# A change to a kernel

A Trainium2 kernel in raw Bass. Each change is traced through the code before it is run; then its result is given, and at the end why.

## The inputs

From the reference program:

~~~python
D_MODEL = 1024
BATCH = 1
SEQ = 512
DEPTH = 2
N_EVEN = (DEPTH + 1) // 2
N_ODD = DEPTH // 2
D_FF = 2816
RMS_EPS = 1e-6
ROPE_THETA = 10000.0
GLA_HEADS = 4
GLA_DK = 64
GLA_DV = 128
GLA_GATE_RANK = 16
GLA_GATE_TAU = 16.0
GLA_CHUNK = 64
POOL_WINDOWS = (2, 4, 8, 16)
POOL_GROUPS = 4
POOL_GROUP_DIM = 128
POOL_DIM = POOL_GROUPS * POOL_GROUP_DIM
ATT_HEADS = 8
ATT_KV_HEADS = 2
ATT_HEAD_DIM = 128
IDX_HEADS = 4
IDX_DIM = 64
TOPK_MAX = 256
Q_BLOCK = 128
EVEN_SIZES = (GLA_HEADS * GLA_DK, GLA_HEADS * GLA_DK, GLA_HEADS * GLA_DV, GLA_HEADS * GLA_DV, GLA_GATE_RANK, POOL_DIM)
EVEN_IN = sum(EVEN_SIZES)
EVEN_SPLITS = tuple(int(s) for s in np.cumsum(EVEN_SIZES)[:-1])
EVEN_MIX = GLA_HEADS * GLA_DV + POOL_DIM
ODD_SIZES = (ATT_HEADS * ATT_HEAD_DIM, ATT_KV_HEADS * ATT_HEAD_DIM, ATT_KV_HEADS * ATT_HEAD_DIM, IDX_HEADS * IDX_DIM, IDX_DIM, IDX_HEADS)
ODD_IN = sum(ODD_SIZES)
ODD_SPLITS = tuple(int(s) for s in np.cumsum(ODD_SIZES)[:-1])
CHUNK = 64
def setup_inputs(seed=0):
    out = dict(first_inputs(seed))
    for name, value in second_inputs(seed + 1).items():
        if name != "x":
            out[name + "_2"] = value
    return out
def setup_inputs(seed=0):
    import zlib
    import numpy as np
    out = dict(_drawn_inputs(seed))
    spreads = {}
    factors = {'ffn1_norm': 3.213,
     'ffn2_norm': 4.175,
     'gla_out_norm': 14.901,
     'pool_scale': 10.645,
     'final_norm': 2.782,
     'ada_b_2': 3.18,
     'a_norm_w_2': 3.113,
     'b_qn_w_2': 8.0,
     'b_kn_w_2': 8.0}
    for name, (base, spread) in spreads.items():
        noise = np.random.default_rng([zlib.crc32(name.encode()), seed]).standard_normal(out[name].shape)
        drawn = base * np.exp(spread * noise) if base else spread * noise
        out[name] = __import__('jax').numpy.asarray(drawn.astype(out[name].dtype))
    for name, factor in factors.items():
        out[name] = (out[name] * factor).astype(out[name].dtype)
    return out
~~~

## The kernel

This version passes the check below. Parts that the changes do not touch are left out, as marked.

~~~python
from contextlib import ExitStack
import concourse.bass as bass
from concourse import mybir
ALU = mybir.AluOpType
ACT = mybir.ActivationFunctionType
AX = mybir.AxisListType
F32 = mybir.dt.float32
F32R = mybir.dt.float32r
I32 = mybir.dt.int32
P = 128
T = 512
D = 1024
# ... lines 13 to 31 left out
FOX_HEADS, FOX_DH = 16, 64
INV_BLOCK = 16
INV_PART = 64
RAW, SPLIT, BANKS = 4, 4, 4
# ... lines 36 to 66 left out
class Steps:
    def __init__(self, sem, names, lead=0):
        self.sem, self.names, self.n, self.lead = sem, list(names), len(names), lead
        self.at = {name: k + 1 + lead for k, name in enumerate(self.names)}
        assert len(self.at) == self.n
        self.next = 0
    def done(self, name):
        assert self.names[self.next % self.n] == name, (name, self.names[self.next % self.n])
        self.next += 1
        return self.sem, 1
    def after(self, name, turn=0):
        return self.sem, turn * self.n + self.at[name]
    def turns_before(self, turn):
        return self.sem, turn * self.n + self.lead
# ... lines 81 to 84 left out
def first_and_second_block(nc, a, out):
    with ExitStack() as ctx:
        def sem(name):
            return ctx.enter_context(nc.semaphore(name))
# ... lines 89 to 108 left out
        sq = [tile(f"sq{k}", 46 + k) for k in range(2)]
# ... lines 110 to 116 left out
        ident, ones, ones64 = sb("ident", P), sb("ones", P), sb("ones64", P)
# ... lines 118 to 129 left out
        eps_c, half_pi, nfox_b, dt_b, neg_a, eps2_c, eps_qk = (small[:, k:k + 1] for k in range(7))
# ... lines 131 to 145 left out
        bank = [ctx.enter_context(nc.psum_tensor(f"bank{k}", [P, T], F32)) for k in range(8)]
# ... lines 147 to 150 left out
        block_done = sem("block_done")
        tile_free = sem("tile_free")
# ... lines 153 to 170 left out
        both_added, three_added, low_added, all_added = (sem(f"{n}_added") for n in ("both", "three", "low", "all"))
# ... lines 172 to 298 left out
        def down_act(act, b0, kts, after, begun=0):
# ... lines 300 to 316 left out
        def down_dve(dve, b0, t0, kts, scale, after=None, begun=0, behind=None):
# ... lines 318 to 443 left out
            def after(k):
                fold_hi(act, gain, k, ready, count0)
                square_act(act, r, k, ready, count0)
            return after
        def fold_dve(dve, gain, run, ready, count0):
            def after(k):
                dve.wait_ge(ready, count0 + k)
                dve.wait_ge(x_hi_done, KT * run + k + 1)
                x = slice(k * T, k * T + T)
                dve.scalar_tensor_tensor(x_lo[:, x], hres[:, x], gain[:, k:k + 1], x_hi[:, x].bitcast(F32),
                                         ALU.mult, ALU.subtract).then_inc(x_ready, 1)
# ... lines 455 to 504 left out
        def ffn_sp(sp, f, wi, wo, behind=None):
            b0, _ = BASE[f"ffn{f}"]
            def own(o, i=0, n=0, raws=0):
# ... lines 508 to 653 left out
        def ffn_dve(dve, f, r, after, first=None, gain=None):
# ... lines 655 to 814 left out
        def seven_pe(pe, f, one):
# ... lines 816 to 842 left out
            pe.sem_inc(block_done, 2 * SEVEN_N)
# ... lines 844 to 848 left out
        def left_act(act, f, n):
# ... lines 850 to 853 left out
            else:
                act.wait_ge(block_done, b - 3 + SPLIT + 1)
            act.activation(w_hi[slot_of(f, 1)][:, RIGHT_H], w_raw[raw_of(b) % RAW][:, LEFT_H], ACT.Copy).then_inc(left_hi, 1)
        def both_act(act, f, n):
# ... lines 858 to 861 left out
            else:
                act.wait_ge(block_done, seven_block(f, 0) - 2 + SPLIT + 1)
            act.activation(w_hi[slot_of(f, 2)][:, LEFT_H], w_both[:], ACT.Copy).then_inc(both_hi, 1)
        def row_act(act, f, n):
# ... lines 866 to 869 left out
            else:
                act.wait_ge(block_done, b - 4 + SPLIT + 1)
            act.activation(w_hi[slot_of(f, 0)][:], w_raw[raw_of(b) % RAW][:], ACT.Copy).then_inc(row_hi, 1)
        def low_act(act, f, n):
# ... lines 874 to 877 left out
            else:
                act.wait_ge(block_done, b - 1 + SPLIT + 1)
# ... lines 880 to 901 left out
        def seven_h_hi(act, f, n):
            act.wait_ge(prod_done, seven_pair(f, n))
            if n == OWN_LAST:
                act.wait_ge(own_lo, 4 * SEVEN.index(f) + 4)
            act.activation(h_hi[:, col(seven_col(SEVEN_AT + n))], prod[(SEVEN_AT + n) % 2][:], ACT.Copy).then_inc(h_hi_done, 1)
        def next_hi(act, f, k):
# ... lines 908 to 911 left out
            act.activation(w_hi[b % SPLIT][:], w_raw[raw_of(b) % RAW][:], ACT.Copy).then_inc(w_hi_done, 1)
        def seven_act(act, f):
# ... lines 914 to 918 left out
            def high(s):
                act.wait_ge(prod_done, pair + s)
                if s == 1:
                    act.wait_ge(own_lo, 4 * SEVEN.index(f) + 3)
# ... lines 923 to 938 left out
            for n in range(SEVEN_N):
                if n + 1 < SEVEN_N:
                    row_act(act, f, n + 1)
                else:
                    act.sem_inc(w_hi_done, 2 * SEVEN_N)
# ... lines 944 to 1010 left out
        def seven_dve(dve, f):
# ... lines 1012 to 1014 left out
            def gate(s):
                o = o0 + 2 * s
                dve.wait_ge(block_done, SPLIT + b0 + o + 1)
                dve.tensor_tensor(gate_s[s][:], bank[(t0 + o) % BANKS][:], rstd[:], ALU.mult).then_inc(tile_free, 1)
            def up(s):
                o = o0 + 2 * s + 1
                dve.wait_ge(block_done, SPLIT + b0 + o + 1)
# ... lines 1022 to 1053 left out
            for n in range(1, SEVEN_N):
# ... lines 1055 to 1063 left out
                else:
                    dve.sem_inc(w_lo_done, 2 * SEVEN_N)
# ... lines 1066 to 1085 left out
            dve.wait_ge(rstd_ones, SEVEN.index(f) + 1)
# ... lines 1087 to 1129 left out
        class Gla:
# ... lines 1131 to 1159 left out
            pool = Steps(sem("gla_pool"), ["ones", "reset"] + [n for g in (3, 2, 1, 0) for n in gla_windows(g)])
# ... lines 1161 to 1179 left out
        def gla_pe(pe, run, r):
            G, s = Gla, Gla.pe
            def project(n, part=None):
                if not part:
                    pe.wait_ge(tile_free, G.t0 + GLA_BLOCKS.index(n) + 1)
                products(pe, gla_block(n), gla_bank(n)[:], x_of(x_hi), x_of(x_lo), range(KT), True, True, part=part, parts=4)
            def v_turned(h):
                pe.wait_ge(*gla_taken(f"v{h}"))
                if h >= 2:
                    pe.wait_ge(*G.act.after(f"vt{h - 2}"))
                for t in range(TT):
                    mm = pe.transpose(bank[4 + h % 2][:, t * P:t * P + P], G.v[h][:, t * P:t * P + P], ident[:])
                mm.then_inc(*s.done(f"vt{h}"))
            def key_values(m):
                pe.wait_ge(*G.act.after(f"vt{2 * m + 1}"))
# ... lines 1195 to 1205 left out
            def scores(h):
                m, r = h // 2, slice(64 * (h % 2), 64 * (h % 2) + 64)
                pe.wait_ge(*(G.dve.after(f"pr{h - 2}") if h >= 2 else G.act.after(f"vt{h + 2}")))
# ... lines 1209 to 1227 left out
            def squares_summed(h):
                pe.wait_ge(*G.act.after(f"sq{h}"))
                pe.wait_ge(*G.dve.after(f"pw{5 - h}" if h >= 2 else f"add1{(6, 5)[h]}"))
                pe.matmul(bank[6 + h % 2][:], ones[:], G.o_sq[h % 2][:], start=True, stop=True).then_inc(*s.done(f"sum{h}"))
# ... lines 1232 to 1301 left out
            def part(q, kts, first, last):
# ... lines 1303 to 1314 left out
                if last:
                    mm.then_inc(block_done, 1)
# ... lines 1317 to 1323 left out
        def gla_act(act, r, after):
# ... lines 1325 to 1330 left out
            for m in range(2):
                gb = par[:, R_GATEB + m:R_GATEB + m + 1]
                act.wait_ge(*G.pe.after(f"z{m}"))
                act.activation(G.zb[m][:], bank[4 + m][:], ACT.Identity, bias=gb).then_inc(*s.done(f"zb{m}"))
                act.activation(G.az[m][:], bank[4 + m][:], ACT.Abs, bias=gb).then_inc(*s.done(f"az{m}"))
            for m in range(2):
                act.wait_ge(*s.after(f"az{m}"))
                act.activation(G.rel[m][:], G.az[m][:], ACT.Exp, scale=-1.0).then_inc(*s.done(f"ez{m}"))
            for m in range(2):
                act.wait_ge(*s.after(f"ez{m}"))
                act.activation(G.az[m][:], G.rel[m][:], ACT.Ln, bias=1.0).then_inc(*s.done(f"lz{m}"))
            split(4)
            for m in range(2):
                tau = 1.0 / GLA_TAU
                act.wait_ge(*G.dve.after(f"rel{m}"))
                act.activation(G.zb[m][:], G.rel[m][:], ACT.Exp, scale=tau).then_inc(*s.done(f"eq{m}"))
                act.activation(G.az[m][:], G.rel[m][:], ACT.Exp, scale=-tau).then_inc(*s.done(f"ek{m}"))
                act.activation(G.e_mid[m], c3(G.cum[m])[:, :, 31], ACT.Exp, scale=tau).then_inc(*s.done(f"e_mid{m}"))
                act.activation(G.e_all[m], c3(G.cum[m])[:, :, 63], ACT.Exp, scale=tau).then_inc(*s.done(f"e_all{m}"))
                act.wait_ge(*G.dve.after(f"end{m}"))
                act.activation(G.e_end[m], G.end[m], ACT.Exp, scale=tau).then_inc(*s.done(f"e_end{m}"))
            split(5)
            split(6)
            def v_copied(h):
                act.wait_ge(*G.pe.after(f"vt{h}"))
                act.activation(gla_v_all[:, :].rearrange("p (t c) -> p t c", c=T)[:, :, h * P:h * P + P],
                               bank[4 + h % 2][:, :].rearrange("p (t c) -> p t c", c=P), ACT.Copy).then_inc(*s.done(f"vt{h}"))
# ... lines 1358 to 1369 left out
            def squares(*heads):
                for h in heads:
# ... lines 1372 to 1374 left out
                    act.activation(G.o_sq[h % 2][:], bank[4 + h % 2][:], ACT.Square).then_inc(*s.done(f"sq{h}"))
                for h in heads:
                    act.activation(G.o_n[h][:], bank[4 + h % 2][:], ACT.Copy, scale=par[:, R_GLAN + h:R_GLAN + h + 1]).then_inc(*s.done(f"oc{h}"))
            def logarithms(*heads):
                for h in heads:
                    act.wait_ge(*G.pe.after(f"sum{h}"))
                    act.activation(G.o_rs[h][:], bank[6 + h % 2][:], ACT.Ln, bias=eps_c, scale=1.0 / P).then_inc(*s.done(f"ln{h}"))
# ... lines 1382 to 1393 left out
            for h in range(4):
                act.wait_ge(*s.after(f"ln{h}"))
                act.activation(G.o_rs[h][:], G.o_rs[h][:], ACT.Exp, scale=-0.5).then_inc(*s.done(f"rs{h}"))
# ... lines 1397 to 1408 left out
        def gla_dve(dve, r, after):
            G, s = Gla, Gla.dve
            def taken(n):
                u = GLA_BLOCKS.index(n)
                split_lo(dve, G.b0 + u + AHEAD)
                dve.wait_ge(block_done, SPLIT + G.b0 + u + 1)
# ... lines 1415 to 1512 left out
            for q in range(KT):
# ... lines 1514 to 1516 left out
                dve.wait_ge(block_done, SPLIT + b + q + 1)
# ... lines 1518 to 1520 left out
        def gla_pool(pool):
            G, s = Gla, Gla.pool
            pool.wait_ge(*gla_taken("a"))
            pool.memset(G.reset[:], 1.0).then_inc(*s.done("ones"))
            pool.wait_ge(*s.after("ones"))
# ... lines 1526 to 1549 left out
        class Dsa:
# ... lines 1551 to 1554 left out
            bias = [tile(f"dsa_bias{t}", 16 + t, dt=F32R) for t in range(TT)]
# ... lines 1556 to 1625 left out
        def dsa_pe(pe, run, r):
# ... lines 1627 to 1631 left out
            def swap(r):
                pe.wait_ge(*dsa_taken(S.ropes.index(r)))
# ... lines 1634 to 1642 left out
            def index(t):
                for h in range(IDX_HEADS):
                    x = slice(64 * (h % 2), 64 * (h % 2) + 64)
                    if t > 1:
                        pe.wait_ge(*S.act.after(f"rl{t - 1}{h}"))
                    pe.matmul(bank[4 + h][:], S.qi[h // 2][x, t * P:t * P + P], S.kk[x, :], start=True, stop=True).then_inc(*s.done(f"is{t}{h}"))
# ... lines 1649 to 1660 left out
            def values_turned():
                for f in range(2):
# ... lines 1663 to 1666 left out
                    mm.then_inc(*s.done(f"vt{f}"))
            def scores(u):
# ... lines 1669 to 1675 left out
                if h == 0:
                    pe.wait_ge(*S.dve.after(f"bias{t}"))
                out = bank[u % 4][:, 0:keys]
                pe.matmul(out, S.q[h][:, t * P:t * P + P], S.k[g][:, 0:keys], start=True, stop=False)
                pe.matmul(out, ident_r[:], S.bias[t][:, 0:keys], start=False, stop=True).then_inc(*H.pe.done(f"s{u}"))
# ... lines 1681 to 1727 left out
        def dsa_act(act, r, after):
# ... lines 1729 to 1731 left out
            def waves(m):
# ... lines 1733 to 1736 left out
                act.activation(S.cos[m][:], S.cos[m][:], ACT.Sin, bias=half_pi, scale=-1.0).then_inc(*s.done(f"cos{m}"))
# ... lines 1738 to 1749 left out
            for d in range(12):
# ... lines 1751 to 1754 left out
                act.wait_ge(block_done, SPLIT + S.b0 + 3 + d + 1)
# ... lines 1756 to 1769 left out
            def values_out(f):
                act.wait_ge(*S.pe.after(f"vt{f}"))
                for t in range(2 * f, 2 * f + 2):
                    act.activation(S.v_tok[:, 2 * t * P:2 * t * P + 2 * P], bank[6 + f][:, (t % 2) * 2 * P:(t % 2) * 2 * P + 2 * P],
                                   ACT.Copy, scale=rs4[:, t:t + 1]).then_inc(*s.done(f"vt{t}"))
# ... lines 1775 to 1798 left out
        def dsa_dve(dve, r, after):
# ... lines 1800 to 1811 left out
            def taken(u, dst):
                split_lo(dve, S.b0 + u + AHEAD)
                dve.wait_ge(block_done, SPLIT + S.b0 + u + 1)
# ... lines 1815 to 1830 left out
            dve.wait_ge(block_done, SPLIT + S.b0 + 1)
            first, own, upper = bank[S.t0 % BANKS], slice(0, 64), slice(64, P)
# ... lines 1833 to 1859 left out
            def largest(n):
# ... lines 1861 to 1864 left out
                else:
                    dve.wait_ge(*s.after(f"bias{t - 1}" if t > 1 else "diag1"))
                dve.max(S.top8, w).then_inc(*s.done(f"top{t}_{k}"))
            def taken_out(n):
# ... lines 1869 to 1872 left out
                if k == DSA_ROUNDS - 1:
                    dve.wait_ge(*s.after(f"out{t}_{k}"))
                    dve.tensor_scalar(S.bias[t][:, 0:dsa_keys(t)], w, TAKEN / 2, NEG, ALU.is_gt, ALU.mult).then_inc(*s.done(f"bias{t}"))
            for d in range(12):
# ... lines 1877 to 1883 left out
                if d == 3:
                    dve.wait_ge(*S.act.after("cos0"))
                    dve.tensor_copy(S.bias[0][:, 0:P], causal_r[:].bitcast(F32)).then_inc(*s.done("bias0"))
# ... lines 1887 to 1954 left out
        class Gdn:
# ... lines 1956 to 1958 left out
            sq, dn_off = ([tile(f"gdn_{n}{h}", k + h) for h in range(2)] for n, k in (("sq", 10), ("dn_off", 12)))
# ... lines 1960 to 1978 left out
            prep_pool = Steps(sem("gdn_prep_pool"), ["gates", "ones", "reset", "zero"])
# ... lines 1980 to 2012 left out
        class GdnNext:
            pe = Steps(sem("gdn_next_pe"), ["sums"])
            act = Steps(sem("gdn_next_act"), ["cw0", "cw1", "cs0", "cw2", "cs1", "sq_q", "sq_k", "cw3", "ss",
# ... lines 2016 to 2025 left out
        class GdnTurn:
            pe = Steps(sem("gdn_pe"), ["kt", "kk", "qk", "vt_0", "vt_1"] + [f"sel{g}" for g in range(4)]
# ... lines 2028 to 2099 left out
        def gdn_pe(pe, run):
# ... lines 2101 to 2107 left out
            def halves(step, *ops):
                pe.sem_inc(G.halves_begun, 1)
# ... lines 2110 to 2126 left out
            def out_tile(at, i, p, q):
# ... lines 2128 to 2131 left out
                for h, n in enumerate(("Oa", "Ob")):
# ... lines 2133 to 2135 left out
                    x, s = slice(q * P, q * P + P), b % SPLIT
# ... lines 2137 to 2139 left out
                    if q == KT - 1:
                        mm.then_inc(block_done, 1)
                if q < KT - 1:
                    mm.then_inc(G.out_done, 1)
            def sums_next(j):
                for u, n in ((0, "q"), (1, "k")):
                    pe.wait_ge(*N.act.after(f"sq_{n}", j))
                    mm = pe.matmul(second(0)[64 * u:64 * u + 64], ones[:, 0:64], G.sq[u][:], start=True, stop=True)
                mm.then_inc(*N.pe.done("sums"))
# ... lines 2149 to 2167 left out
            def turn(j, p, i, at):
# ... lines 2169 to 2191 left out
                four(first(1), kT, G.qT, "qk")
# ... lines 2193 to 2197 left out
                beside("vt")
# ... lines 2199 to 2259 left out
                for h in range(2):
                    act(f"sq_{h}")
                    mm = pe.matmul(first(0)[64 * h:64 * h + 64], ones[:, 0:64], G.W3[h][:], start=True, stop=True)
                mm.then_inc(*H.pe.done("sums"))
                beside("sums")
            gdn_turns(pe, turn)
            at = GdnAt("end")
            def share(q, h, begins):
# ... lines 2268 to 2275 left out
                s = b % SPLIT
# ... lines 2277 to 2281 left out
                if q == KT - 1:
                    mm.then_inc(block_done, 1)
# ... lines 2284 to 2298 left out
        def gdn_act(act, after):
# ... lines 2300 to 2305 left out
            act.activation(G.x[r, :], G.raw[r, :], ACT.Identity, bias=dt_b[r, :]).then_inc(*s.done("x"))
            act.activation(G.ax[r, :], G.raw[r, :], ACT.Abs, bias=dt_b[r, :]).then_inc(*s.done("ax"))
            act.wait_ge(*s.after("ax"))
            act.preload_act_table_set("natural_log_exp_and_others")
            act.activation(G.ex[r, :], G.ax[r, :], ACT.Exp, scale=-1.0).then_inc(*s.done("ex"))
            act.wait_ge(*s.after("ex"))
            act.activation(G.ax[r, :], G.ex[r, :], ACT.Ln, bias=1.0).then_inc(*s.done("ln"))
            act.activation(neg_a[r, :], neg_a[r, :], ACT.Exp).then_inc(*s.done("ea"))
# ... lines 2314 to 2322 left out
            def squares(j, odd, p=None):
                if p is not None:
                    act.wait_ge(*GdnOut.dve.after("lo_1", p))
                for u in range(2):
                    act.wait_ge(*N.act.after(f"cs{u}", j))
                    act.activation(G.sq[u][:], gdn_conv(u, odd)[:], ACT.Square).then_inc(*N.act.done(f"sq_{'qk'[u]}"))
            def sums(j):
                act.wait_ge(*N.pe.after("sums", j))
                act.activation(G.sq[1][:], second(0)[:], ACT.Copy).then_inc(*N.act.done("ss"))
            def roots(j):
                act.wait_ge(*N.act.after("ss", j))
                act.activation(G.sq[0][:], G.sq[1][:], ACT.Ln, bias=eps_qk, scale=scale_qk).then_inc(*N.act.done("ln"))
                a, b = slice(0, 64), slice(64, P)
                act.wait_ge(*N.act.after("ln", j))
                act.activation(G.sq[1][a, :], G.sq[0][b, :], ACT.Exp, scale=-0.5)
                act.activation(G.sq[1][b, :], G.sq[0][b, :], ACT.Exp, scale=-0.5).then_inc(*N.act.done("rs_k"))
                act.wait_ge(*N.act.after("rs_k", j))
                act.activation(G.sq[0][b, :], G.sq[0][a, :], ACT.Exp, scale=-0.5).then_inc(*N.act.done("half_q"))
                act.wait_ge(*N.act.after("half_q", j))
                act.activation(G.sq[0][a, :], G.sq[0][a, :], ACT.Exp, scale=-0.5).then_inc(*N.act.done("rs_q"))
            def gate_rows(j):
                act.wait_ge(G.gb_loaded, j * 32 + 32)
                for h in range(2):
                    act.activation(G.eg_row[h][:], G.gb[h][:], ACT.Exp).then_inc(*N.act.done(f"eg_{h}"))
            def decays(j):
                for h in range(2):
                    act.wait_ge(*N.pool.after(f"db_{h}", j))
                    act.activation(G.dec[h][:], G.dec[h][:], ACT.Exp).then_inc(*N.act.done(f"dec_{h}"))
# ... lines 2351 to 2356 left out
            act.activation(G.eg, G.g, ACT.Exp).then_inc(*s.done("eg"))
# ... lines 2358 to 2364 left out
            sums(0)
# ... lines 2366 to 2368 left out
            act.activation(G.egl, first(0)[:, 0:64], ACT.Exp).then_inc(*s.done("egl"))
# ... lines 2370 to 2373 left out
            act.activation(G.kd, G.diff, ACT.Exp).then_inc(*s.done("kd"))
            for u in (2, 3):
                silu(u, 0, front, 0)
            def spread_roots(p, O):
                a, b, own = slice(0, 64), slice(64, P), (0 if O is GdnEnd else p)
                act.wait_ge(*H.pe.after("sums", p))
                act.activation(G.W5[0][:], first(0)[:], ACT.Ln, bias=eps_c, scale=1.0 / P).then_inc(*O.act.done("ln"))
                act.wait_ge(*O.act.after("ln", own))
                act.activation(G.W5[1][a, :], G.W5[0][b, :], ACT.Exp, scale=-0.5)
                act.activation(G.W5[1][b, :], G.W5[0][b, :], ACT.Exp, scale=-0.5).then_inc(*O.act.done("rs_1"))
                act.wait_ge(*O.act.after("rs_1", own))
                act.activation(G.W5[0][b, :], G.W5[0][a, :], ACT.Exp, scale=-0.5).then_inc(*O.act.done("half_0"))
            def first_root(p, O):
                a, own = slice(0, 64), (0 if O is GdnEnd else p)
                act.wait_ge(*O.act.after("half_0", own))
                act.activation(G.W5[0][a, :], G.W5[0][a, :], ACT.Exp, scale=-0.5).then_inc(*O.act.done("rs_0"))
            def inverse_roots(p):
                O = GdnOut
# ... lines 2392 to 2397 left out
            def high(p):
                for h in range(2):
                    act.wait_ge(*GdnOut.dve.after(f"o_{h}", p))
                    act.activation(G.o_hi[h][:], G.sq[h][:], ACT.Copy).then_inc(*GdnOut.act.done(f"hi_{h}"))
            def turn(j, p, i, at):
                pe, dve, pool, own = ((lambda n, S=S: act.wait_ge(*S.after(n, j))) for S in (H.pe, H.dve, H.pool, H.act))
# ... lines 2404 to 2454 left out
                if more:
                    sums(j + 1)
# ... lines 2457 to 2476 left out
                for h in range(2):
                    pe(f"o{TT - 1}_{h}")
                    run(f"sq_{h}", G.W3[h][:], second(h)[:], ACT.Square)
                for h in range(2):
                    if more:
                        act.wait_ge(*N.pool.after("n_q", j + 1))
                    run(f"oc_{h}", G.sq[h][:], second(h)[:], ACT.Copy, scale=par[:, R_GDNN:R_GDNN + 1])
# ... lines 2484 to 2488 left out
            def end_hi(h):
                act.wait_ge(*E.dve.after(f"o_{h}"))
                act.activation(G.o_hi[h][:], G.sq[h][:], ACT.Copy).then_inc(*E.act.done(f"hi_{h}"))
# ... lines 2492 to 2500 left out
        def gdn_dve(dve):
# ... lines 2502 to 2523 left out
            def scaled_gates():
                for h in range(2):
                    dve.wait_ge(*H.act.after(f"oc_{h}", p))
                    dve.wait_ge(*last.taken(f"z{h}", 0))
                    dve.tensor_tensor(G.sq[h][:], G.sq[h][:], G.zs[h][:], ALU.mult).then_inc(*E.dve.done(f"z_{h}"))
            def share_low(h):
                dve.wait_ge(*E.act.after(f"hi_{h}"))
                dve.tensor_tensor(G.o_lo[h][:], G.sq[h][:], G.o_hi[h][:].bitcast(F32), ALU.subtract).then_inc(*E.dve.done(f"lo_{h}"))
            def scaled_share(h):
                dve.wait_ge(*E.act.after(f"rs_{h}"))
                dve.wait_ge(*E.dve.after(f"z_{h}"))
                dve.tensor_tensor(G.sq[h][:], G.sq[h][:], G.W5[h][:], ALU.mult).then_inc(*E.dve.done(f"o_{h}"))
# ... lines 2536 to 2572 left out
            def normed(p):
                for h in (1, 0):
                    dve.wait_ge(*GdnOut.act.after(f"rs_{h}", p))
                    dve.wait_ge(*H.act.after(f"oc_{h}", p))
                    dve.tensor_tensor(G.sq[h][:], G.sq[h][:], G.W5[h][:], ALU.mult).then_inc(*GdnOut.dve.done(f"on_{h}"))
            def gated(p, gates):
                for h in range(2):
                    dve.wait_ge(*GdnOut.dve.after(f"on_{h}", p))
                    dve.wait_ge(*gates[h])
                    dve.tensor_tensor(G.sq[h][:], G.sq[h][:], G.zs[h][:], ALU.mult).then_inc(*GdnOut.dve.done(f"o_{h}"))
            def low(p):
                for h in range(2):
                    dve.wait_ge(*GdnOut.act.after(f"hi_{h}", p))
                    dve.tensor_tensor(G.o_lo[h][:], G.sq[h][:], G.o_hi[h][:].bitcast(F32), ALU.subtract).then_inc(*GdnOut.dve.done(f"lo_{h}"))
            def turn(j, p, i, at):
                pe, act, pool, own = ((lambda n, S=S: dve.wait_ge(*S.after(n, j))) for S in (H.pe, H.act, H.pool, H.dve))
                odd, more = 1 - gdn_odd(at), at.kind != "last"
                def done(step):
                    return H.dve.done(step)
# ... lines 2592 to 2606 left out
                for h in range(2):
                    own(f"m_{h}")
# ... lines 2609 to 2613 left out
                for h in range(2):
                    pe("qk")
                    dve.wait_ge(*N.act.after(f"dec_{h}", j))
                    tt(f"at_{h}", G.attnT[h][:], first(1)[:], G.dec[h][:], ALU.mult)
                for k in range(GDN_STEPS):
# ... lines 2619 to 2622 left out
                    if k:
                        own(f"tb{k - 1}")
# ... lines 2625 to 2627 left out
                    own(f"ta{k}")
                    tt(f"tb{k}", G.inv[:, :, k + 1:INV_BLOCK], G.inv[:, :, k + 1:INV_BLOCK], G.tmp[:, :, 0:n], ALU.add)
                own(f"tb{GDN_STEPS - 1}")
# ... lines 2631 to 2633 left out
                own("P")
# ... lines 2635 to 2657 left out
                own("hb")
# ... lines 2659 to 2673 left out
                for t in range(TT):
# ... lines 2675 to 2688 left out
                    for h in range(2):
# ... lines 2690 to 2693 left out
                        if t:
                            own(f"s{t - 1}_{h}")
# ... lines 2696 to 2713 left out
        def gdn_pool(pool):
# ... lines 2715 to 2717 left out
            pool.memset(G.reset[:], 1.0).then_inc(*s.done("ones"))
            pool.wait_ge(*s.after("ones"))
# ... lines 2720 to 2722 left out
            def front(j, odd):
# ... lines 2724 to 2729 left out
                for u, n in ((1, "k"), (0, "q")):
                    x = gdn_conv(u, odd)
                    pool.wait_ge(*N.act.after(f"rs_{n}", j))
                    pool.tensor_tensor(x[:], x[:], G.sq[u][:], ALU.mult).then_inc(*N.pool.done(f"n_{n}"))
# ... lines 2734 to 2742 left out
            def turn(j, p, i, at):
# ... lines 2744 to 2754 left out
                tt("eye", G.inv[:, :, :], eye16[:, :].rearrange("p (c i) -> p c i", c=1).to_broadcast(by_chunk),
                   ones[:, 0:1].rearrange("p (c i) -> p c i", c=1).to_broadcast(by_chunk), ALU.mult)
# ... lines 2757 to 2760 left out
                    dve("PT" if p is None else "vb")
                    front(j + 1, 1 - gdn_odd(at))
            gdn_turns(pool, turn)
        class Fox:
            b0, t0 = BASE["fox"]
            f, x, ax, ex, all_ones, cum = (tile(f"fox_{n}", 38 + k if k < 4 else 31 + k) for k, n in enumerate(("f", "x", "ax", "ex", "all_ones", "cum")))
            hi48, c_parts = tile("fox_hi48", 37, dt=F32R), tile("fox_c_parts", 45, dt=F32R)
            q2, q3, k2, k3 = ([tile(f"fox_{n}_{h}", 8 + 2 * k + h, dt=F32R) for h in range(2)] for k, n in enumerate(("q2", "q3", "k2", "k3")))
            q, k, v = (tile(f"fox_{n}", 16 + t) for t, n in enumerate(("q", "k", "v")))
            z, v_tok = [tile(f"fox_z{m}", 19 + m) for m in range(2)], [tile(f"fox_v_tok{m}", (21, 30)[m]) for m in range(2)]
            sq, sd = ([tile(f"fox_{n}{k}", t + k) for k in range(2)] for n, t in (("sq", 31), ("sd", 33)))
            p_all, pT = [tile(f"fox_p{h}", 36 + 3 * h, 3) for h in range(2)], [tile(f"fox_pT{k}", t) for k, t in enumerate((42, 43, 47, 35, 44))]
            gated = tile("fox_gated", 46)
            act = Steps(sem("fox_act"), ["x", "ax", "ex", "ln", "high", "own_high"])
# ... lines 2775 to 2784 stand in the diff
            pe = Steps(sem("fox_turn_pe"), [f"s{u}" for u in units] + [f"t{u}" for u in units] + ["v"])
            act = Steps(sem("fox_turn_act"), [f"ex{u}" for u in units] + [n for u in units for n in [f"pc{u}"] + ["zs"] * (u == 5)] + ["hi"], 2 * 8 + 2)
            dve = Steps(sem("fox_turn_dve"), [n for u in units for n in [f"mx{u}", f"nm{u}"] + [f"ri{u - 1}"] * (u > 0)] + ["ri7", "ga", "lo"], 1)
            pool = Steps(sem("fox_turn_pool"), [f"pn{u}" for u in units])
        FOX_EARLY = AHEAD
        FOX_W, FOX_PAIRS = FOX_HEADS * FOX_DH, FOX_HEADS // 2
        def fox_turns(eng, body):
            with eng.Fori(0, FOX_PAIRS // 2 - 1) as i:
                for m in range(2):
                    body(i * 2 + m, i, m, False)
            for m in range(2):
                body(FOX_PAIRS - 2 + m, FOX_PAIRS // 2 - 1, m, m == 1)
        def fox_block(m, u):
            return Fox.b0 + 1 + 4 * m + u
        def fox_bank(m, u):
            return bank[(Fox.t0 + 1 + 4 * m + u) % BANKS]
        def fox_taken(m, u, i):
            return tile_free, BANKS + Fox.t0 + 1 + 4 * m + u + 1 + i * 8
# ... lines 2803 to 2811 left out
            return Fox.pT[k][:, c:c + T - b * P]
        def fox_rows(h):
            return slice(64 * h, 64 * h + 64), slice(64 - 64 * h, P - 64 * h)
        def fox_sp(sp):
            w, b0 = a["b_w_in_2"][0], Fox.b0
            wf = weight_cols(w, slice(4 * FOX_W, 4 * FOX_W + FOX_HEADS))
            load_parts(sp, b0, 2, tuple((wf, (c, c + FOX_HEADS)) for c in (0, 32, 64, 96)))
            with sp.Fori(0, FOX_PAIRS // 2) as i:
                for m in range(2):
                    for u in range(4):
                        load(sp, fox_block(m, u), weight_cols(w, bass.ds(i * (2 * P) + (u * FOX_W + m * P), P)), i, 8)
            down_sp(sp, a["b_w_out_2"][0], b0 + FOX_P, KT)
        def fox_next_pe(pe, n, j, m, i):
            F, N = Fox, FoxNext
            k, part = divmod(n, 4)
# ... lines 2827 to 2836 stand in the diff
                    mm = pe.transpose(fox_bank(m, 2)[:, t * P:t * P + P], F.v[:, t * P:t * P + P], ident[:])
# ... lines 2838 to 2855 stand in the diff
                    act.wait_ge(*scored)
                for h in range(2):
                    r = fox_rows(h)[0]
                    act.activation(F.q2[h][r, :], F.q[r, :], ACT.Copy).then_inc(*N.act.done(f"q2_{h}"))
                for h in range(2):
                    r, other = fox_rows(h)
                    act.activation(F.q2[h][other, :], F.q[r, :], ACT.Copy).then_inc(*N.act.done(f"qq_{h}"))
            if n == 13:
                act.wait_ge(*N.dve.after("n_k", j))
                for h in range(2):
                    r = fox_rows(h)[0]
                    act.activation(F.k2[h][r, :], F.k[r, :], ACT.Copy).then_inc(*N.act.done(f"k2_{h}"))
            if n == 15:
                act.wait_ge(*N.pe.after("vt", j))
                act.activation(F.v_tok[m % 2][:], fox_bank(m, 2)[:], ACT.Copy).then_inc(*N.act.done("vt"))
        def fox_next_dve(dve, n, j, m, i, scored):
            F, N = Fox, FoxNext
            def take(k, dst):
                dve.wait_ge(block_done, SPLIT + fox_block(m, k) + 1 + i * 8)
                dve.tensor_copy(dst[:], fox_bank(m, k)[:]).then_inc(tile_free, 1)
            def normed(k, x, row):
                n = "qk"[k]
                dve.wait_ge(*N.act.after(f"rs_{n}", j))
                dve.scalar_tensor_tensor(x[:], x[:], par[:, row:row + 1], F.sd[k][:], ALU.mult, ALU.mult).then_inc(*N.dve.done(f"n_{n}"))
            if n % 4 == 1:
                split_lo(dve, fox_block(m, n // 4) + AHEAD, i, 8)
            if n == 4:
                take(0, F.q)
            if n == 8:
                take(1, F.k)
            if n == 9:
                normed(0, F.q, R_QN)
            if n == 10:
                if scored:
                    dve.wait_ge(*scored)
                for h in range(2):
                    other = fox_rows(h)[1]
                    dve.tensor_scalar(F.k3[h][other, :], F.c_parts[other, :].bitcast(F32), fox_pick[other, bass.ds(j * 2 + h, 1)], None,
                                      ALU.mult).then_inc(*N.dve.done(f"cs_{h}"))
            if n == 11:
                for h in range(2):
                    r = fox_rows(h)[0]
                    dve.wait_ge(*N.act.after(f"q2_{h}", j))
                    dve.tensor_tensor(F.q3[h][r, :], F.q[r, :], F.q2[h][r, :].bitcast(F32), ALU.subtract).then_inc(*N.dve.done(f"ql_{h}"))
            if n == 12:
                take(2, F.v)
                normed(1, F.k, R_KN)
            if n == 14:
                for h in range(2):
                    r, other = fox_rows(h)
                    dve.wait_ge(*N.act.after(f"k2_{h}", j))
                    dve.tensor_tensor(F.k2[h][other, :], F.k[r, :], F.k2[h][r, :].bitcast(F32), ALU.subtract).then_inc(*N.dve.done(f"kl_{h}"))
            if n == 15:
                take(3, F.z[m % 2])
        def fox_next_pool(pool, j):
            F, N = Fox, FoxNext
            for h in range(2):
                r = fox_rows(h)[0]
                pool.wait_ge(*N.act.after(f"k2_{h}", j))
                pool.tensor_tensor(F.k3[h][r, :], F.k2[h][r, :].bitcast(F32), ones[r, 0:1].to_broadcast([64, T]), ALU.mult).then_inc(*N.pool.done(f"k3_{h}"))
        def fox_pe(pe, run):
# ... lines 2917 to 2920 left out
            for n in range(4, 16):
                fox_next_pe(pe, n, 0, 0, 0)
            def turn(j, i, m, last):
                def scores(u):
                    h, t = divmod(u, TT)
                    out, keys, x = bank[4 + u % 2], fox_keys(u), slice(t * P, t * P + P)
                    if u == 0:
                        pe.wait_ge(*N.dve.after("kl_1", j))
                        pe.wait_ge(*N.pool.after("k3_1", j))
                        pe.wait_ge(*N.act.after("vt", j))
# ... lines 2931 to 2950 left out
                for n in range(16):
                    if not last:
                        fox_next_pe(pe, n, j + 1, m + 1, i)
# ... lines 2954 to 2961 left out
            def output(q, kts):
                b, out = F.b0 + FOX_P + q, bank[(F.t0 + FOX_P + q) % BANKS]
                for kt in kts:
# ... lines 2965 to 2970 left out
                    pe.matmul(out[:], w_hi[b % SPLIT][:, w], h_hi[:, x], start=kt == 0, stop=False)
                    pe.matmul(out[:], w_hi[b % SPLIT][:, w], h_lo[:, x], start=False, stop=False)
                    mm = pe.matmul(out[:], w_lo[b % SPLIT][:, w], h_hi[:, x], start=False, stop=kt == KT - 1)
                if kts[-1] == KT - 1:
                    mm.then_inc(block_done, 1)
# ... lines 2976 to 2982 left out
        def fox_act(act, after):
            F, N, H, s = Fox, FoxNext, FoxTurn, Fox.act
            act.sem_inc(H.act.sem, H.act.lead)
            project_act(act, F.b0, 1)
            act.preload_act_table_set("natural_log_exp_and_others")
            def forget():
                r = slice(0, P)
                act.wait_ge(tile_free, BANKS + F.t0 + 1)
                act.activation(F.x[r, :], F.f[r, :], ACT.Identity, bias=nfox_b[r, :]).then_inc(*s.done("x"))
                act.activation(F.ax[r, :], F.f[r, :], ACT.Abs, bias=nfox_b[r, :]).then_inc(*s.done("ax"))
                act.wait_ge(*s.after("ax"))
                act.activation(F.ex[r, :], F.ax[r, :], ACT.Exp, scale=-1.0).then_inc(*s.done("ex"))
                act.wait_ge(*s.after("ex"))
                act.activation(F.ax[r, :], F.ex[r, :], ACT.Ln, bias=1.0).then_inc(*s.done("ln"))
            def sums():
                act.wait_ge(*F.dve.after("cum"))
                act.activation(F.c_parts[:], F.cum[:], ACT.Copy, scale=-(FOX_DH ** 0.5)).then_inc(*s.done("high"))
                act.activation(F.hi48[:], F.cum[:], ACT.Copy, scale=-(FOX_DH ** 0.5)).then_inc(*s.done("own_high"))
            for n in range(16):
                fox_next_act(act, n, 0, 0, 0, None)
                if n == 5:
                    forget()
                if n == 9:
                    sums()
            def turn(j, i, m, last):
                act.preload_act_table_set("natural_log_exp_and_others")
                for n in range(16):
                    if not last and n < 8:
                        fox_next_act(act, n, j + 1, m + 1, i, H.pe.after("s7", j))
                    if n < 8:
                        act.wait_ge(*H.dve.after(f"nm{n}", j))
                        act.activation(fox_p(n), bank[4 + n % 2][:, 0:fox_keys(n)], ACT.Exp, bias=nmax[:, n:n + 1],
                                       scale=FOX_DH ** -0.5, accum_out=rowsum[:, n:n + 1]).then_inc(*H.act.done(f"ex{n}"))
                    else:
# ... lines 3017 to 3020 left out
                        if not last:
                            fox_next_act(act, n, j + 1, m + 1, i, H.pe.after("s7", j))
                        if last and u == 2:
                            split_hi(act, F.b0 + FOX_P + AHEAD)
                        if u == 5:
                            act.wait_ge(*fox_taken(m, 3, i))
# ... lines 3027 to 3031 left out
        def fox_dve(dve, after):
# ... lines 3033 to 3035 left out
            dve.sem_inc(H.dve.sem, 1)
            for n in range(16):
                fox_next_dve(dve, n, 0, 0, 0, None)
                if n == 8:
# ... lines 3040 to 3042 left out
                    dve.wait_ge(*F.pool.after("ones"))
                    dve.tensor_tensor_scan(F.cum[r, :], F.all_ones[r, :], F.x[r, :], 0.0, ALU.mult, ALU.add).then_inc(*s.done("cum"))
                if n == 9:
                    for h in range(2):
                        other = fox_rows(h)[1]
                        one = ones[other, 0:1].to_broadcast([64, T])
                        fill = dve.tensor_tensor(F.q3[h][other, :], one, one, ALU.mult)
                    fill.then_inc(*s.done("ones"))
                    dve.wait_ge(*F.act.after("own_high"))
                    for q in (32, 96):
                        low = dve.scalar_tensor_tensor(F.c_parts[q:q + 32, :], F.cum[q:q + 32, :], -(FOX_DH ** 0.5), F.hi48[q:q + 32, :].bitcast(F32),
# ... lines 3054 to 3056 left out
            def turn(j, i, m, last):
# ... lines 3058 to 3064 left out
                for n in range(16):
                    if n < 8:
# ... lines 3067 to 3069 left out
                        dve.tensor_scalar(nmax[:, n:n + 1], rowsum[:, n:n + 1], -FOX_DH ** -0.5, None, ALU.mult).then_inc(*H.dve.done(f"nm{n}"))
# ... lines 3071 to 3081 left out
        def fox_pool(pool):
            F, H = Fox, FoxTurn
            pool.wait_ge(tile_free, resid("gdn") + KT - 1)
            pool.memset(F.all_ones[:], 1.0).then_inc(*F.pool.done("ones"))
# ... lines 3086 to 3146 left out
        def start_pool(pool):
# ... lines 3148 to 3157 left out
            pool.sem_inc(rows_zeroed, 1)
# ... lines 3159 to 3161 left out
            step(pool.memset(ones[:], 1.0))
# ... lines 3163 to 3167 left out
            for t, v in ((ones64, 0.0), (swap128, 0.0), (swap64, 0.0), (not_above, 0.0),
                         (in_block, 1.0), (off_block, 1.0)):
                step(pool.memset(t[:], v))
            for r in (slice(0, 64), slice(64, P)):
                step(pool.memset(ones64[r, r], 1.0))
# ... lines 3173 to 3196 left out
        def start_pe(pe):
            pe.sem_inc(block_done, SPLIT)
# ... lines 3199 to 3225 left out
        def start_dve(dve):
            dve.sem_inc(w_lo_done, RAW)
            dve.sem_inc(tile_free, BANKS)
            dve.sem_inc(ada_added, 1)
            dve.sem_inc(ada_summed, 4)
            dve.sem_inc(ada_taken, 2)
            dve.wait_ge(rows_zeroed, 1)
            dve.memset(eps_c, EPS)
# ... lines 3234 to 3255 left out
        def constants_dve(dve):
            dve.wait_ge(consts_made, consts_total[1])
            dve.tensor_copy(ident_r[:], ident[:])
            dve.tensor_copy(ones_r[:], ones[:])
# ... lines 3260 to 3273 left out
        def end_act(act, r):
            gain = par[:, R_FINAL2:R_FINAL2 + KT]
            def after(k):
                if k == KT - 1:
                    act.activation(small[:, 72 + r % 8:73 + r % 8], eps_c, ACT.Sqrt)
                act.wait_ge(tile_free, resid("fox") + k)
                x = slice(k * T, k * T + T)
                if k == KT - 1:
                    square_act(act, r, k, tile_free, resid("fox"))
                act.activation(y_T[:, x], hres[:, x], ACT.Copy, scale=gain[:, k:k + 1]).then_inc(out_normed, 1)
                if k < KT - 1:
                    square_act(act, r, k, tile_free, resid("fox"))
# ... lines 3286 to 3429 left out
~~~

## The check

Each version is built for the chip and then run in the instruction-level simulator with its race detector on. The run must end, and the outputs must be finite and agree with the reference within bounds. A version can fail by a data race, a semaphore race, a deadlock, NaN or inf, wrong values, a read of memory that it has not written, or a refusal by the build. The simulator fills memory that was never written with NaN and refuses most reads of bytes that still belong to an earlier tile.

## Change 1, to the kernel above

~~~diff
--- before.py
+++ after.py
@@ -2775,10 +2775,11 @@
             dve = Steps(sem("fox_dve"), ["log_f", "cum", "ones", "parts"])
             pool = Steps(sem("fox_pool"), ["ones"])
         class FoxNext:
-            pe = Steps(sem("fox_next_pe"), ["sum_q", "sum_k", "vt"])
-            act = Steps(sem("fox_next_act"), ["sq_q", "ln_q", "rs_q", "sq_k", "q2_0", "q2_1", "qq_0", "qq_1", "ln_k", "rs_k", "k2_0", "k2_1", "vt"])
+            pe = Steps(sem("fox_next_pe"), ["sums", "vt"])
+            act = Steps(sem("fox_next_act"), ["sq_q", "sq_k", "ln_0", "ln_1", "rs_q", "q2_0", "q2_1", "qq_0", "qq_1", "rs_k", "k2_0", "k2_1", "vt"])
             dve = Steps(sem("fox_next_dve"), ["n_q", "cs_0", "cs_1", "ql_0", "ql_1", "n_k", "kl_0", "kl_1"])
             pool = Steps(sem("fox_next_pool"), ["k3_0", "k3_1"])
+            sums_begun = sem("fox_sums_begun")
         FOX_UNITS = 2 * TT
         class FoxTurn:
             units = range(2 * TT)
@@ -2827,10 +2828,15 @@
             if part == 0:
                 pe.wait_ge(tile_free, F.t0 + 1 + 4 * m + k + 1 + i * 8)
             products(pe, fox_block(m, k), fox_bank(m, k)[:], x_of(x_hi), x_of(x_lo), range(KT), True, True, i, 8, part, 4)
-            if n in (7, 11):
-                k = (7, 11).index(n)
-                pe.wait_ge(*N.act.after(f"sq_{'qk'[k]}", j))
-                pe.matmul(fox_bank(m, k)[:], ones64[:], F.sq[k][:], start=True, stop=True).then_inc(*N.pe.done(f"sum_{'qk'[k]}"))
+            if n == 8:
+                pe.wait_ge(*fox_taken(m, 1, i))
+                pe.wait_ge(*N.act.after("sq_k", j))
+                pe.sem_inc(N.sums_begun, 1)
+                for k in range(2):
+                    for h in range(2):
+                        own, other = fox_rows(h)
+                        mm = pe.matmul(fox_bank(m, h)[other if k else own, :], ones[own, 0:64], F.sq[k][own, :], start=True, stop=True)
+                mm.then_inc(*N.pe.done("sums"))
             if n == 14:
                 pe.wait_ge(*fox_taken(m, 2, i))
                 for t in range(TT):
@@ -2838,18 +2844,25 @@
                 mm.then_inc(*N.pe.done("vt"))
         def fox_next_act(act, n, j, m, i, scored):
             F, N = Fox, FoxNext
+            if n == 8:
+                act.wait_ge(*N.pe.after("sums", j))
+                for h in range(2):
+                    act.activation(F.sq[h][:], fox_bank(m, h)[:], ACT.Ln, bias=eps_c, scale=1.0 / FOX_DH).then_inc(*N.act.done(f"ln_{h}"))
             if n % 4 == 0:
                 split_hi(act, fox_block(m, n // 4) + AHEAD, i, 8)
-            if n in (5, 9):
-                k = (5, 9).index(n)
-                act.wait_ge(*fox_taken(m, k, i))
-                act.activation(F.sq[k][:], (F.q, F.k)[k][:], ACT.Square).then_inc(*N.act.done(f"sq_{'qk'[k]}"))
-            if n in (8, 11):
-                k = (8, 11).index(n)
-                act.wait_ge(*N.pe.after(f"sum_{'qk'[k]}", j))
-                act.activation(F.sd[k][:], fox_bank(m, k)[:], ACT.Ln, bias=eps_c, scale=1.0 / FOX_DH).then_inc(*N.act.done(f"ln_{'qk'[k]}"))
-                act.wait_ge(*N.act.after(f"ln_{'qk'[k]}", j))
-                act.activation(F.sd[k][:], F.sd[k][:], ACT.Exp, scale=-0.5).then_inc(*N.act.done(f"rs_{'qk'[k]}"))
+            if n == 5:
+                act.wait_ge(*fox_taken(m, 0, i))
+                act.activation(F.sq[0][:], F.q[:], ACT.Square).then_inc(*N.act.done("sq_q"))
+            if n == 7:
+                act.wait_ge(block_done, SPLIT + fox_block(m, 1) + 1 + i * 8)
+                act.activation(F.sq[1][:], fox_bank(m, 1)[:], ACT.Square).then_inc(*N.act.done("sq_k"))
+            if n in (9, 11):
+                k = (9, 11).index(n)
+                act.wait_ge(*N.act.after("ln_1", j))
+                for h in range(2):
+                    own, other = fox_rows(h)
+                    root = act.activation(F.sd[k][own, :], F.sq[h][other if k else own, :], ACT.Exp, scale=-0.5)
+                root.then_inc(*N.act.done(f"rs_{'qk'[k]}"))
             if n == 10:
                 act.wait_ge(*N.dve.after("n_q", j))
                 if scored:
~~~

### Trace

1. The hunks, in order.
- Hunk 1: `FoxNext.pe` goes from 3 names to 2 (`sums`, `vt`). `FoxNext.act` keeps 13 names in a new order. A semaphore `fox_sums_begun` is added.
- Hunk 2: PE drops the two `ones64` matmuls at n 7 and 11. At n 8 it issues four 64-row matmuls from `F.sq` into `fox_bank(m, 0)` and `fox_bank(m, 1)`.
- Hunk 3: ACT takes both logarithms at n 8 into `F.sq`. The k square moves to n 7 and reads PSUM. The q root moves to n 9, the k root stays at n 11, and both write `F.sd` by halves.

2. Do the `Steps` names match issue order? `done` asserts it.
- ACT issues sq_q (n 5), sq_k (7), ln_0 and ln_1 (8), rs_q (9), q2_0, q2_1, qq_0, qq_1 (10), rs_k (11), k2_0, k2_1 (13), vt (15). That is the list, 13 long.
- PE issues sums (8) and vt (14), 2 long.
- The printed consumers on DVE and Pool name `rs_q`, `rs_k`, `q2_*` and `k2_*`, which all survive. `sum_q`, `sum_k`, `ln_q` and `ln_k` have no printed user left. Lines 2931 to 2950 and 2954 to 2961 are left out.

3. What do the four matmuls compute? `fox_rows(0)` is (0:64, 64:128) and `fox_rows(1)` is (64:128, 0:64).
- k=0, h=0: bank 0 rows 0:64 get the q sum of head 0.
- k=0, h=1: bank 1 rows 64:128 get the q sum of head 1.
- k=1, h=0: bank 0 rows 64:128 get the k sum of head 0, from `sq[1][0:64]`.
- k=1, h=1: bank 1 rows 0:64 get the k sum of head 1, from `sq[1][64:128]`.
All 128 rows of both banks are written before the Ln reads them. `ones[own, 0:64]` is 64 by 64 of 1.0, so each output row holds the sum over its head.

4. Could `start=True` on the second half wipe the first? The Trainium skill's PSUM page says the cleared region is the bank times the quadrants written, and that only bits are cleared. The halves cover quadrants 0-1 and 2-3, and nothing accumulates, so no sum is lost.

5. Do different row tiles meet in one bank? The same page says two row tiles writing one bank collide. Bank 0 receives only h=0, with contraction rows 0:64. Bank 1 receives only h=1, with rows 64:128. The preceding `products` call at n 8 writes `fox_bank(m, 2)`, a different bank. The older full-array writes to banks 0 and 1 completed before DVE took them, which `fox_taken(m, 1, i)` shows. No pair shares a bank.

6. Are the operands legal and placed? Contraction starts at 0 or 64, output starts at 0 or 64, and 512 fp32 columns fill one bank. ACT reads one half and writes the other in rs_k, as an input [64, 512] to an output [64, 512]; both start on quadrant borders.

7. Do the roots land right?
- n 9 (k=0): `sd[0][0:64]` comes from `sq[0][0:64]` (q head 0), and `sd[0][64:128]` from `sq[1][64:128]` (q head 1).
- n 11 (k=1): `sd[1][0:64]` comes from `sq[0][64:128]` (k head 0), and `sd[1][64:128]` from `sq[1][0:64]` (k head 1).
`scale=1.0 / FOX_DH` and `eps_c` are unchanged. The values agree with the old ones.

8. Are the `F.sq` overwrites ordered? Ln writes `sq[h]` after `act.wait_ge(*N.pe.after("sums", j))`. That count sits on the last matmul, and matmuls complete in program order, so all four reads are over. The Exps wait for `ln_1`, count 4, which covers `ln_0`. The next turn's Square into `sq[0]` comes after ACT's n 13 wait on `n_k`, which needs `rs_k`. The first root of each pair carries no increment, but ACT is strict FIFO and the increment is on the second.

9. Are the banks safe to write and reuse? PE waits for tile_free of k, whose count also covers the earlier q copy, and for `sq_k`, which covers ACT's PSUM read and `sq_q`. The next write to bank 0 is pair j+1's q. Before it PE has met pair j's n 14 wait for `fox_taken(m, 2, i)`, which DVE's take at n 12 raises after its wait for `rs_q`, and `rs_q` follows both Lns; `scores(0)` of turn j also waits `N.act.after("vt", j)`. Old bank 0 and 1 reads by ACT also preceded that `rs_q`.

10. Does a cycle of waits arise? Run n 7 and n 8.
- ACT n 7 waits for `block_done` of the k block, raised by PE's n 7 product, then goes on to ex7. The scores that PE must have issued by then, in bank `4 + u % 2`, need ex5 or earlier for u=7.
- DVE n 8 takes k once that block is done.
- PE n 8 waits for that take and for sq_k, both behind waits that PE n 7 meets.
- ACT n 8 waits for sums ahead of `split_hi(... 2 + AHEAD ...)`. PE's v product precedes the sums, but its weights were split AHEAD blocks earlier; AHEAD's value is left out.
- DVE `split_lo` at n 9 follows take(1).
- In the prologue, DVE n 9 waits rs_q (ACT n 9) and `own_high` from `sums()`, which needs only cum from DVE n 8. ACT reaches it.
No cycle is printed.

11. Does anything read `fox_bank(m, 1)` beside ACT's new Square? Yes. In the prologue ACT and DVE `take(1, F.k)` wait on the same `block_done` value, and neither waits for the other. Both are reads, so no bytes can change between them and the values stay exact in a model that orders accesses by data. The PSUM page does warn that on silicon ScalarE and VectorE reading one bank and quadrant together raise `PSUM_COLLISION`. Whether the simulator's detector treats two reads as a conflict is not shown by any printed line; this stays an open risk. All writes against this bank are ordered with both readers by step 9.

12. What about `sums_begun`? It is incremented by PE alone and never waited on in the print, so no wait can be met by a wrong increment.

13. Early slot use: `sq[1]` is now first written at n 7 of the prologue. The k block's product needs x of the fox layer, which follows the gdn residuals, so the former holders of tile 32 are finished.

14. Weighing: naming, arithmetic, halves, overwrites and waits all close. The riskiest new access is the ACT Square on `fox_bank(m, 1)`. Its later overwrite is closed by `pe.wait_ge(*N.act.after("sq_k", j))`. Its overlap with DVE's copy is two reads, so a bank-conflict report is the one likely way to fail. The forecast is a pass, with B as the alternative.

Verdict before the run: it passes the check (chance of passing: 69 in 100).

### Result

The version failed with a data race.

~~~text
PsumBankConflict: PSUM bank conflict (core 0): Activation READ(bank3) and the earlier DVE READ(bank3) both use PSUM bank 3, partitions 0-31, and nothing orders them: the earlier instruction is DVE instruction #2234 and engine Activation is only synchronized with DVE instructions through #2232.
Prior Instruction I-12160 : DVE TensorCopy wait:S[block_done]>=392 out=[dt.float32@fox_k_265_set:[[512, 128], [1, 512]]] in=[dt.float32@bank3_set:[[512, 128], [1, 512]]]  update:S[tile_free]++1
Current Instruction I-6902 : ACT Activation wait:S[block_done]>=392 out=[dt.float32@fox_sq1_272_set:[[512, 128], [1, 512]]] in=[dt.float32@bank3_set:[[512, 128], [1, 512]], 0, 1, 0] func=ActivationFunctionType.Square  update:S[fox_next_act]++1
~~~

## Trying a fix

Step 11 found this fault: the Square issued at `n == 7` and DVE's `take(1, F.k)` both wait only `block_done` >= 392 and read bank 3. A repair must order them; DVE waiting for `sq_k` keeps the early square that PE needs at n 8.

~~~diff
--- before.py
+++ after.py
@@ -2896,4 +2896,5 @@
                 take(0, F.q)
             if n == 8:
+                dve.wait_ge(*N.act.after("sq_k", j))
                 take(1, F.k)
             if n == 9:
~~~

The wait puts DVE's copy after ACT's Square in the prologue and in every turn, with no semaphore count changed. ACT reaches `sq_k` at n 7 from PE's k block and earlier DVE work, so DVE at n 8 should close no cycle. PE already needs both before the sums. What remains is a fault hidden behind this one, such as reuse of the sum banks or a wait in left-out turn lines. A pass is clearly the likelier outcome. Chance of passing: 85 in 100.

The patched version passed the check.

The run confirms that the added wait orders the two reads of the bank and that no deadlock follows; the patched version was not run on a chip. It cures the fault and keeps the whole change, giving up only the freedom of DVE's copy to start before the Square ends. `act.wait_ge(*fox_taken(m, 1, i))` before the Square would order the pair in the prologue, but in a turn it would deadlock: in left-out DVE turn lines DVE at n 8 waits for ex7 ahead of its take, and ACT issues ex7 after the Square.

## Why change 1 failed

The rule that decides the case is in the PSUM page of the Trainium skill: two engines on one bank and quadrant at once collide, reads against reads included. Before the change ACT squared `F.k` in SBUF after `act.wait_ge(*fox_taken(m, k, i))`, so it never read that bank beside the copy. On a chip, the page measured overlapping ScalarE and VectorE reads as `PSUM_COLLISION`, status 1004, with readers mostly getting wrong data.

The trace in hindsight. Step 11 went wrong in its weighing. It found the pair and cited the warning, then left it as an open risk: "Both are reads, so no bytes can change between them". The hazard is about the bank and quadrant, not about bytes. The page's rule and the two waits side by side were reason enough to forecast a failure before the run.

Step 14 is right that `pe.wait_ge(*N.act.after("sq_k", j))` closes the later overwrite, and it names a bank-conflict report as the likely way to fail. Its error is the forecast of a pass: that wait orders PE after ACT and says nothing of DVE.

Step 10 holds in the part that the patched version leans on: DVE's take at n 8 can wait for ACT's work at n 7, since that work needs PE's n 7 product and nothing that follows the take.

To carry over. When a change moves an operand from an SBUF copy to the PSUM bank itself, check that the new reader is ordered against every other engine's access to that bank and quadrant, reads included; two engines waiting on the same count are not ordered with each other.
